# A change to a kernel

A Trainium2 kernel in raw Bass. Each change is traced through the code before it is run; then its result is given, and at the end why.

## The inputs

From the reference program:

~~~python
D_MODEL = 1024
BATCH = 1
SEQ = 256
DEPTH = 2
N_EVEN = (DEPTH + 1) // 2
N_ODD = DEPTH // 2
EPS = 1e-6
LRU_WIDTH = D_MODEL // 2
LRU_BLOCKS = 8
LRU_BLOCK = LRU_WIDTH // LRU_BLOCKS
CONV_W = 4
LRU_C = 8.0
FOX_HEADS = 8
FOX_HEAD_DIM = (D_MODEL // 2) // FOX_HEADS
FOX_WIDTH = FOX_HEADS * FOX_HEAD_DIM
Q_BLOCK = 128
EVEN_SPLITS = [LRU_WIDTH, 2 * LRU_WIDTH, 2 * LRU_WIDTH + FOX_WIDTH, 2 * LRU_WIDTH + 2 * FOX_WIDTH, 2 * LRU_WIDTH + 3 * FOX_WIDTH]
EVEN_IN = 2 * LRU_WIDTH + 3 * FOX_WIDTH + FOX_HEADS
GLA_HEADS = 4
GLA_DK = (D_MODEL // 2) // GLA_HEADS
GLA_DV = D_MODEL // GLA_HEADS
GLA_RANK = 16
GLA_TAU = 16.0
GLA_CHUNK = 64
GLA_KW = GLA_HEADS * GLA_DK
GLA_VW = GLA_HEADS * GLA_DV
ODD_SPLITS = [GLA_KW, 2 * GLA_KW, 2 * GLA_KW + GLA_VW, 2 * GLA_KW + 2 * GLA_VW]
ODD_IN = 2 * GLA_KW + 2 * GLA_VW + GLA_RANK
D_FF = 2816
N_EXPERTS = 8
TOP_K = 2
D_FF_EXPERT = 3584
N_MIXERS = 4
GROUP_W = D_MODEL // N_MIXERS
HEAD_DIM = 64
FFN_RESID = 0.5
SC_WIDTH = 3
def setup_inputs(seed=0):
    out = dict(first_inputs(seed))
    for name, value in second_inputs(seed + 1).items():
        if name != "x":
            out[name + "_2"] = value
    return out
def setup_inputs(seed=0):
    import zlib
    import numpy as np
    out = dict(_drawn_inputs(seed))
    spreads = {}
    factors = {'ev_ga_b': 8.0,
     'ev_gx_b': 8.0,
     'ev_f_b': 84.68,
     'od_gate_b': 8.159,
     'rk_k_a_2': 32.498,
     'od_head_norm': 2.757}
    for name, (base, spread) in spreads.items():
        noise = np.random.default_rng([zlib.crc32(name.encode()), seed]).standard_normal(out[name].shape)
        drawn = base * np.exp(spread * noise) if base else spread * noise
        out[name] = __import__('jax').numpy.asarray(drawn.astype(out[name].dtype))
    for name, factor in factors.items():
        out[name] = (out[name] * factor).astype(out[name].dtype)
    return out
~~~

## The kernel

This version passes the check below. Parts that the changes do not touch are left out, as marked.

~~~python
import math
from contextlib import ExitStack
import concourse.bass as bass
from concourse import mybir
F32 = mybir.dt.float32
F32R = mybir.dt.float32r
ALU = mybir.AluOpType
ACT = mybir.ActivationFunctionType
AX = mybir.AxisListType
P = 128
S = 256
TT = S // P
D = 1024
KT = D // P
# ... lines 15 to 46 left out
def build(nc, A, out):
    ctx = ExitStack()
    with ctx:
        ctx.enter_context(nc.allow_non_contiguous_dma(reason="small parameter rows"))
# ... lines 51 to 102 left out
        XHI, XLO = X2[:, :, 0, :], X2[:, :, 1, :]
# ... lines 104 to 119 left out
        ROWS = sb("rows", [P, 3, P])
# ... lines 121 to 144 left out
        BANKS = ctx.enter_context(nc.psum_tensor("bank", [P, 8, 512], F32))
        BANK = [BANKS[:, i, :] for i in range(8)]
# ... lines 147 to 152 left out
        hid_ready gate_lo gate_sum gate_ready up_lo rx_mm rx_made hid_made h_ready y_ready ssq_ready root_of_ssq y_ssq y_gained y_mean root_of_y diag_ready tp_ready xhi_ready x_ready ident_ready first_tp first_ready consts_ready cols_tp cols_ready
# ... lines 154 to 156 left out
        conv_ready gates_mm sig_ready aexp_ready lru_ready evhi_ready pn_ready root_in root_ready spx_ready spe_ready small_ready cum_ready cumev_ready
# ... lines 158 to 189 left out
            rows_of(f"mix_pre{l}", vec(A["mix_pre_g_2"][l]), 0)
            rows_of(f"ffn2_pre{l}", vec(A["ffn2_pre_g_2"][l]), 0)
        rows_of("head_norm", vec(A["od_head_norm"][0]), 0)
        rows_of("lam", vec(A["ev_lambda"][0]), 0)
        rows_of("conv_w", A["ev_conv_w"][0].rearrange("t (k p) -> (t k) p", p=P), 0)
        rows_of("conv_b", vec(A["ev_conv_b"][0]), 0)
        rows_of("ga_b", vec(A["ev_ga_b"][0]), 0)
        rows_of("gx_b", vec(A["ev_gx_b"][0]), 0)
        for l in range(2):
            for n, src in (("sc_conv_w", None), ("rk_mu", None), ("rk_w0", None), ("rk_a0", None), ("rk_k_k", None),
                           ("rk_k_a", None), ("rk_r_k", None), ("rk_ln_w", None), ("rk_ln_b", None),
                           ("cm_conv_w", None), ("cm_conv_b", None), ("cm_ln_w", None), ("cm_ln_b", None)):
                a = A[n + "_2"][l]
                if n in ("sc_conv_w", "cm_conv_w"):
                    a = a.rearrange("t (k p) -> (t k) p", p=P)
                elif n == "rk_r_k":
                    a = a.rearrange("(k x) d -> k (x d)", x=2)
                else:
                    a = vec(a)
                rows_of(f"{n}{l}", a, 1 + l)
        rows_of("gate_b", vec(A["od_gate_b"][0]), 1)
        FIRST_ROWS, FIRST_COLS = SIL[0:KT, 0, 0:P], SIL[:, 1, 0:KT]
        def col(name, i=0):
            if name == "norm_mix0":
                return FIRST_COLS[:, i:i + 1]
            tile, r = row_at[name]
            return COLS[:, tile, r + i:r + i + 1]
        def colr(name, n):
            tile, r = row_at[name]
            return COLS[:, tile, r:r + n]
        c = Carve()
        GA, GX = c(4, P), c(4, P)
        FB = c(8)
        EV_KEEP = c.at
        XR = c(4, S + 4)
        YR, Q, KZ = c(4, S), c(4, S), c(8, S)
        V = c(2, 512)
        XC, RG, IG, AE, TH = c(4, S), c(4, S), c(4, S), c(4, S), c(4, S)
        FLT = c(S, parts=8)
        SPX, SPE, SPN, SPR, SPS, SPP, SP = (c(20) for _ in range(7))
        c.at += -(ARENA_AT // 4 + c.at) % 128
        CTQ, CTK = (nc.alloc_sbuf_tensor_at(name, [P, S], F32R, offset=ARENA_AT + 4 * (c.at + at))
                    for name, at in (("ctq", 0), ("ctk", S)))
        CTH = nc.alloc_sbuf_tensor_at("cth", [P, 8, S], F32R, offset=ARENA_AT + 4 * (ARENA_W - 2 * D))
        c.at += 2 * S
        EYER, MASKR = (nc.alloc_sbuf_tensor_at(name, [P, P], F32R, offset=ARENA_AT + 4 * (c.at + at))
                       for name, at in (("eyer", 0), ("maskr", P)))
        c.at += 2 * P
        LFP = c(TT, P)
        HEAD = c(8)
# ... lines 240 to 246 stand in the diff
        RTP = [nc.alloc_sbuf_tensor_at(f"rt{part}", [P, KT, NE], F32R, offset=ARENA_AT + 4 * (c.at + i * KT * NE))
               for i, part in enumerate(("hi", "lo"))]
        c.at += 2 * KT * NE
        LOGT = c(S, parts=NE)
        c.at += (XHI_AT - ARENA_AT - 4 * c.at) % 512 // 4
        MOE_OVER = c.at
        OQ, OK, OV, OG = c(4, S), c(4, S), c(2, D), c(2, D)
        LRT = c(S, parts=16)
        GXX, GE, BC_, EB, ENB = c(4, S), c(4, S), c(4, S), c(4, S), c(4, S)
        KSR = c(2, 512)
        SCT = c(2, 512)
        ST = c(4, 256)
        MOE_END = c.at
        GATES = c(TT, NE)
        LOGITS, TOP, EQ1, EQ2 = c(TT, NE), c(TT, NE), c(TT, NE), c(TT, NE)
        GSM = c(TT, 8)
        SDEC = c(4, 4)
        ON = ARENA[:, MOE_OVER:MOE_OVER + 2 * D].rearrange("p (t d) -> p t d", t=TT)
        MSK, POS = c(TT, NE), c(TT, NE)
        FLAG = c(8)
        FLAG_I = FLAG[0:1, 0:1].bitcast(mybir.dt.int32)
        over = [MOE_OVER]
        def rounded(name, *dims):
            n = math.prod(dims)
            t_ = nc.alloc_sbuf_tensor_at(name, [P, *dims], F32R, offset=ARENA_AT + 4 * over[0])
            over[0] += n
            assert over[0] <= MOE_END
            return t_
        XG = [[rounded(f"xg{b}{part}", KT, 2 * P) for part in ("hi", "lo")] for b in range(2)]
        PSEL = rounded("psel", TT, NE, P)
        PSELT = rounded("pselt", NE, S)
        YEH, YEL = rounded("yeh", D), rounded("yel", D)
        HNH, HNL = ([part[:, 4 * t:4 * t + 4, :] for t in range(TT)] for part in (XHI, XLO))
        SILG, HIDG, HIDGHI, HIDGLO = (x[:, :, :].rearrange("p a b -> p (a b)") for x in (SIL, HID, HIDHI, HIDLO))
        c.at = over[0] = MOE_OVER
        DSIL, DHID = c(TT, GW), c(TT, GW)
        over[0] = c.at
        DHIDHI, DHIDLO = rounded("dhidhi", TT, GW), rounded("dhidlo", TT, GW)
        N_GROUPS = NE * GROUPS
        def m_chunk(G, i):
            return MOE["c0"] + (i if G == 0 else 12 * G - 4 + i)
        c = Carve(ARENA_W)
        UPW = c(256)
        SGW = c(4, P)
        SGB = c(P, parts=4)
        SGG, SGBB = c(256), c(256)
        ID2 = c(64)
        GB, GC, XA = c(2, S), c(2, S), c(2, S + 4)
        UU, VR = c(2, S), c(2, S)
        Z1, Z2 = c(2, S), c(2, S + 32)
# ... lines 297 to 347 left out
        def _(sp):
# ... lines 349 to 356 left out
            def rows(w, at_):
# ... lines 358 to 361 left out
            for ph in plan:
# ... lines 363 to 367 left out
                elif ph["kind"] == "out":
                    for i, kt in enumerate(ph.get("order", range(KT))):
                        load(c0 + i, (c0 + i) % RING, rows(ph["w"], kt * P))
                elif ph["kind"] == "moe":
                    for G in range(N_GROUPS + 1):
# ... lines 373 to 379 left out
                        if G > 0:
                            e, g = divmod(G - 1, GROUPS)
                            for j in range(4):
                                c_ = m_chunk(G, (8 if G < N_GROUPS else 0) + j)
                                load(c_, c_ % RING, rows(ph["w2"][e], g * GW + j * P))
                else:
# ... lines 386 to 394 left out
                    load(c0 + 4, (c0 + 4) % RING, rows(w2, 0))
                    with sp.Fori(1, F // 2) as i:
                        b = c0 + 6 * i - 1
                        w13(0, 2 * i, b, c0 + 5)
                        load(b + 2, (c0 + 7) % RING, rows(w2, (2 * i - 1) * P))
                        w13(0, 2 * i + 1, b + 3, c0 + 8)
                        load(b + 5, (c0 + 10) % RING, rows(w2, (2 * i) * P))
                    load(c0 + 3 * F - 1, (c0 + 3 * F - 1) % RING, rows(w2, (F - 1) * P))
# ... lines 403 to 411 left out
        def _(pool):
# ... lines 413 to 455 left out
            for c in range(2):
                b = slice(64 * c, 64 * c + 64)
                link(nc.gpsimd.tensor_copy(MASKS[b, 6, :], IDENT[b, b]))
                link(nc.gpsimd.tensor_tensor(MASKS[b, 7, :], UPPER[b, b], IDENT[b, b], ALU.subtract))
# ... lines 460 to 509 left out
        def _(pe):
# ... lines 511 to 516 left out
            def x_wait(first, kt):
                if first:
                    pe.wait_ge(s["x_ready"], nxt("x_ready"))
            def unit(ph, u, lo=0, hi=KT, banks=None, bank_unused=False):
                row, n, pieces = ph["units"][u]
                q = ph["q0"] + u
                if lo == 0 and not bank_unused:
                    wait(pe, "bank_free", q if banks else q - 1)
                for i, _, k0, kn in pieces:
                    c_ = ph["c0"] + i
                    wh, wl = (w[:, c_ % RING, 0:kn * n].rearrange("p (k n) -> p k n", k=kn) for w in (WHI, WLO))
                    for kt in range(max(k0, lo), min(k0 + kn, hi)):
# ... lines 529 to 532 left out
                        for t in range(TT if row else 1):
                            for a, (w, x) in enumerate(((wh, XHI), (wh, XLO), (wl, XHI))):
# ... lines 535 to 543 left out
            def up(c_, slot, q, qb, first, n):
                wait(pe, "bank_free", q - 1)
                for half in range(2):
# ... lines 547 to 554 left out
                    def by_low(start, stop):
                        for kt in range(KT):
                            mm_ = mm(bank[:, 0:S], wl[:, kt, :], XHI[:, kt, :], start=(start and kt == 0),
                                     stop=(stop and kt == KT - 1), skip_group_check=True)
                        return mm_
                    if first and half == 0:
                        for kt in range(KT):
                            pe.wait_ge(s["xhi_ready"], nxt("xhi_ready"))
                            mm(bank[:, 0:S], wl[:, kt, :], XHI[:, kt, :], start=(kt == 0), stop=False,
                               skip_group_check=True)
                            pe.wait_ge(s["x_ready"], nxt("x_ready"))
# ... lines 566 to 612 left out
            def moe_dense():
                def up(c_, slot, prior):
                    if not (isinstance(prior, int) and prior == 0):
                        pe.wait_ge(s["m_hidlo"], 2 * prior)
                    for i in range(8):
                        pe.wait_ge(s["lo_ready"], c_ + i + 1)
                        wh, wl = halves(slot + i)
                        for kk in range(2):
                            kt = 2 * (i % 4) + kk
                            for t in range(TT):
                                ts = slice(t * P, (t + 1) * P)
                                for a, (x, w) in enumerate(((XHI, wh), (XHI, wl), (XLO, wh))):
# ... lines 625 to 664 left out
            def moe_sparse():
# ... lines 666 to 675 left out
                def combine(bank, e, t, h):
                    hs = slice(h * 512, (h + 1) * 512)
# ... lines 678 to 700 left out
                def up_half(G, half):
                    e = G // GROUPS
                    xh, xl = XG[(e // 2) % 2]
                    slots = slice((e % 2) * P, (e % 2 + 1) * P)
# ... lines 705 to 828 left out
            def even_mixer(pr, ou):
                q0 = pr["q0"]
                def u(k, lo=0, hi=KT):
                    unit(pr, k, lo, hi)
# ... lines 833 to 846 left out
                pe.wait_ge(s["small_ready"], 1)
                mm(BANK[2][:, 0:P], LFP[:, 0, :], UPPER[:, :], start=True, stop=True)
                mm(BANK[2][:, P:S], LFP[:, 0, :], ONES[:, :], start=True, stop=False)
                mm(BANK[2][:, P:S], LFP[:, 1, :], UPPER[:, :], start=False, stop=True).then_inc(s["cum_ready"], 1)
                for k in range(6, 10):
                    u(k)
                pe.wait_ge(s["cols_ready"], 1)
                pe.wait_ge(s["conv_ready"], 1)
                for w, b in ((GA, 4), (GX, 6)):
                    for i in range(4):
                        last = mm(BANK[b + i // 2][:, (i % 2) * S:(i % 2 + 1) * S], w[:, i, :], XC[:, i, :],
                                  start=True, stop=True)
                    last.then_inc(s["gates_mm"], 1)
                for k in range(10, 13):
                    u(k)
                pe.wait_ge(s["loads_done"], 16 * N_LOADS)
                pe.wait_ge(s["consts_ready"], 2)
                pe.wait_ge(s["sig_ready"], 8)
                turn_columns(1, 3)
                x_at = nxt("x_ready", KT) - KT
                def out_part(kt, t):
                    c_ = ou["c0"] + kt
                    if t == 0:
                        wait(pe, "lo_ready", c_ + 1)
                        pe.wait_ge(s["x_ready"], x_at + kt + 1)
                    wh, wl = WHI[:, c_ % RING, :], WLO[:, c_ % RING, :]
                    for a, (x, w) in enumerate(((XHI, wh), (XHI, wl), (XLO, wh))):
                        for h in range(2):
                            last = mm(YB[t][h][:, :], x[:, kt, t * P:(t + 1) * P], w[:, h * 512:(h + 1) * 512],
                                      start=(kt == 0 and a == 0), stop=(kt == KT - 1 and a == 2))
                    if t == TT - 1:
                        last.then_inc(s["chunk_used"], 1)
                    elif kt == KT - 1:
                        last.then_inc(s["y_ready"], 1)
                def scores(v):
                    h, t = v // 2, v % 2
                    n = (t + 1) * P
                    wait(pe, "prob_ready", v - 1)
                    wait(pe, "bank_free", pr["q0"] + 12 + 2 * (h // 2))
                    mm(BANK[2 + t][:, 0:n], CTH[:, h, t * P:(t + 1) * P], CTK[:, 0:n], start=True, stop=False,
                       skip_group_check=True)
                    mm(BANK[2 + t][:, t * P:n], EYER[:, :], MASKR[:, :], start=False, stop=False, skip_group_check=True)
                    mm(BANK[2 + t][:, 0:n], Q[:, h // 2, t * P:(t + 1) * P], KZ[:, h, 0:n],
                       start=False, stop=True, skip_group_check=True).then_inc(s["score_ready"], 1)
                def turn_probs(v):
                    t = v % 2
                    pe.wait_ge(s["pn_ready"], v + 1)
                    wait(pe, "probt_copied", v - 1 if v <= 8 else v)
                    bank = BANK[4 + t] if v < 8 else BANK[1]
                    for b in range(t + 1):
                        last = tr(bank[:, b * P:(b + 1) * P], PR[:, t, b * P:(b + 1) * P], IDENT[:, :])
# ... lines 898 to 909 stand in the diff
                scores(0)
                scores(1)
                u(13)
                for v in range(16):
                    if v == 0:
                        u(14)
                        pe.wait_ge(s["cols_ready"], 2)
                    elif v < 7:
                        u(15 + (v - 1) // 2, (v - 1) % 2 * KT // 2, ((v - 1) % 2 + 1) * KT // 2)
                    elif v > 7:
                        if v == 8:
                            pe.wait_ge(s["probt_copied"], 8)
                        if v == 12:
                            pe.wait_ge(s["x_ready"], x_at + 6)
                        out_part((v - 8) % 4, (v - 8) // 4)
                    if v + 2 < 16:
                        scores(v + 2)
                    turn_probs(v)
                    if v:
                        values(v - 1)
                out_part(4, 0)
                values(15)
                out_part(4, 1)
                for kt in range(5, KT):
                    for t in range(TT):
                        out_part(kt, t)
            def odd_mixer(pr, ou):
                q0 = pr["q0"]
                def u(k, lo=0, hi=KT, banks=None):
                    unit(pr, k, lo, hi, banks)
                u(0)
                u(1)
                pe.wait_ge(s["bank_free"], q0 + 1)
                pe.wait_ge(s["router_ready"], 32)
                for i in range(4):
                    last = mm(BANK[6 + i // 2][:, (i % 2) * S:(i % 2 + 1) * S], GW2[:, i * P:(i + 1) * P], LRT[:, :],
                              start=True, stop=True)
                last.then_inc(s["gate_mm"], 1)
                for k in range(2, 9):
                    u(k)
                unit(pr, 9, bank_unused=True)
                pe.wait_ge(s["kdec_ready"], 1)
                for t in range(TT):
                    for h in range(4):
                        last = tr(BANK[6 + t][:, h * P:(h + 1) * P], GXX[:, h, t * P:(t + 1) * P], IDENT[:, :])
                last.then_inc(s["kstp_ready"], 1)
                pe.wait_ge(s["bank_free"], q0 + 9)
                for t in range(TT):
                    for h in range(4):
                        last = mm(BANK[t][:, h * P:(h + 1) * P], ENB[:, h, t * P:(t + 1) * P],
                                  EB[:, h, t * P:(t + 1) * P], start=True, stop=True)
# ... lines 961 to 1011 left out
                x_at = nxt("x_ready", KT) - KT
                for kt in range(KT):
# ... lines 1014 to 1019 left out
                    pe.wait_ge(s["x_ready"], x_at + kt + 1)
                    wh, wl = WHI[:, c_ % RING, :], WLO[:, c_ % RING, :]
                    for t in range(TT):
                        for a, (x, w) in enumerate(((XHI, wh), (XHI, wl), (XLO, wh))):
# ... lines 1024 to 1029 left out
            def router():
                for kt in range(KT):
                    pe.wait_ge(s["x_ready"], nxt("x_ready"))
                    for a, (w, x) in enumerate(((0, XHI), (1, XHI), (0, XLO))):
# ... lines 1034 to 1047 left out
            def hybrid(l, pr, ou):
                R = range
                q0 = pr["q0"]
                def u(k, lo=0, hi=KT):
                    unit(pr, k, lo, hi)
                def heads(h):
                    return 64 * (h % 2), h // 2, slice(h * P, (h + 1) * P), slice(h * 64, (h + 1) * 64)
# ... lines 1055 to 1092 left out
                def block(c):
                    return slice(64 * c, 64 * c + 64)
                def pairs(lh, rh, n, whole):
                    for par in R(2):
# ... lines 1097 to 1099 left out
                        for t in R(TT):
                            for hp in R(2):
# ... lines 1102 to 1105 left out
                                else:
                                    for c in R(2):
                                        ts = slice(t * P + 64 * c, t * P + 64 * c + 64)
# ... lines 1109 to 1214 left out
                def chunk(n):
                    return n // 2, slice(64 * (n % 2), 64 * (n % 2) + 64)
# ... lines 1217 to 1265 left out
                for n in R(1, 4):
                    for h in R(4):
                        o, i, _, _ = heads(h)
                        ts = slice(n * 64, (n + 1) * 64)
# ... lines 1270 to 1278 left out
                for pos, kt in enumerate(MIX_ORDER):
# ... lines 1280 to 1300 left out
                    for t in R(TT):
                        for a, (x, w) in enumerate(((XHI, wh), (XHI, wl), (XLO, wh))):
# ... lines 1303 to 1339 left out
        def _(act):
# ... lines 1341 to 1344 left out
            def split_hi(c_, slot, n=1024):
# ... lines 1346 to 1348 left out
                nc.scalar.copy(WHI[:, slot, 0:n], RAW[:, slot, 0:n]).then_inc(s["hi_ready"], 1)
# ... lines 1350 to 1371 left out
            def gain(name):
                for b in range(4):
                    act.wait_ge(s["tp_ready"], nxt("tp_ready"))
                    for j in range(2):
                        kt = 2 * b + j
                        af(XHI[:, kt, :], BANK[4 + b][:, j * S:(j + 1) * S], ACT.Copy, scale=col(name, kt))\
                            .then_inc(s["xhi_ready"], 1)
            def ffn(ph, m=0, T=None, n=S):
# ... lines 1380 to 1391 left out
                def gate_lo(t_, m_):
                    b = (qs + t_) % 2
                    act.wait_ge(s["chunk_used"], cs + (3 * t_ if t_ else 1) + 6 * m_)
                    nc.scalar.copy(GATE_LO[:, b, :], BANK[2 * b][:, S:2 * S]).then_inc(s["gate_lo"], 1)
                def up_lo(t_, m_):
                    b = (qs + t_) % 2
                    act.wait_ge(s["chunk_used"], cs + (3 * t_ + 1 if t_ else 2) + 6 * m_)
                    nc.scalar.copy(UP_LO[:, b, :], BANK[2 * b + 1][:, S:2 * S]).then_inc(s["up_lo"], 1)
# ... lines 1400 to 1425 left out
            def moe_dense():
# ... lines 1427 to 1432 left out
                def turned(n):
                    for t in range(TT):
                        act.wait_ge(s["d_tp"], 2 * n + t + 1)
                        nc.scalar.copy(DHIDHI[:, t, :], BANK[t][:, :]).then_inc(s["m_hidhi"], 1)
                act.wait_ge(s["hnl_ready"], TT)
                for b in range(4):
                    act.wait_ge(s["m_tp"], b + 1)
                    for j in range(2):
                        kt = 2 * b + j
                        af(XHI[:, kt, :], BANK[4 + b][:, j * S:(j + 1) * S], ACT.Copy, scale=col("norm_ffn1", kt))\
# ... lines 1443 to 1465 left out
            def moe_sparse():
                naux = [0]
                def aux(G, half):
                    e, g = divmod(G, GROUPS)
                    u = 2 * (g - 1) + half
                    if g in (1, 2):
                        naux[0] += 1
                        if e == 0:
                            act.wait_ge(s["aux_mm"], naux[0])
                            nc.scalar.copy(PSELT[:, 2 * u:2 * u + 2, :],
                                           BANK[7][:, :].rearrange("p (e n) -> p e n", e=2)).then_inc(s["aux_free"], 1)
                    elif g >= 3 and e % 2 == 1 and e < NE - 1:
                        naux[0] += 1
                        if u < 8:
                            act.wait_ge(s["aux_mm"], naux[0])
                            nc.scalar.copy(XG[((e + 1) // 2) % 2][0][:, 2 * (u - 4):2 * (u - 4) + 2, :],
                                           BANK[7][:, :].rearrange("p (k n) -> p k n", k=2))\
                                .then_inc(s["aux_free"], 1)
                def hidden_hi(G):
                    act.wait_ge(s["m_tp"], G + 1)
                    nc.scalar.copy(HIDGHI, BANK[6][:, :]).then_inc(s["m_hidhi"], 1)
# ... lines 1487 to 1497 left out
                def expert_out(e, used):
                    act.wait_ge(s["chunk_used"], used)
                    for h in range(2):
                        nc.scalar.copy(YEH[:, h * 512:(h + 1) * 512], BANK[4 + h][:, :]).then_inc(s["yeh_ready"], 1)
                top[0] = MOE["c0"] + LEAD
                for u in range(4):
                    act.wait_ge(s["rows_done"], u + 1)
                    nc.scalar.copy(XG[0][0][:, 2 * u:2 * u + 2, :],
# ... lines 1506 to 1517 left out
                nc.scalar.copy(YEH[:, 0:512], BANK[4][:, :]).then_inc(s["yeh_ready"], 1)
                act.wait_ge(s["chunk_used"], m_chunk(N_GROUPS, 3) + 1)
                nc.scalar.copy(YEH[:, 512:1024], BANK[5][:, :]).then_inc(s["yeh_ready"], 1)
                load_root()
                ahead(m_chunk(N_GROUPS, 3), LEAD, end)
            def post(ph):
                for t in range(TT):
# ... lines 1525 to 1528 left out
                    for h in range(2):
                        if h:
                            act.wait_ge(s["y_gained"], nxt("y_gained", 2) - 1)
                        af(XLO[:, 4 * t + 2 * h:4 * t + 2 * h + 2, :], YB[t][h][:, :].rearrange("p (a b) -> p a b", a=2),
                           ACT.Square, scale=ROOT_D[t] if ph["kind"] == "ffn" else D ** -0.5,
                           accum_out=STAT[:, 4 + 2 * h + t:5 + 2 * h + t]).then_inc(s["y_ssq"], 1)
                        if t == TT - 1:
                            act.wait_ge(s["y_mean"], nxt("y_mean"))
                            af(STAT[:, 18 + h:19 + h], STAT[:, 8 + h:9 + h], ACT.Sqrt).then_inc(s["root_of_y"], 1)
            def even_mixer(pr, ou):
                c0, q0, oc = pr["c0"], pr["q0"], ou["c0"]
                def evict(u, dst, func, scale=1.0):
                    act.wait_ge(s["chunk_used"], c0 + u + 4)
                    act.wait_ge(s["bank_free"], q0 + u)
                    af(dst, BANK[(q0 + u) % 2][:, 0:S], func, scale=scale).then_inc(s["bank_free"], 1)
                def evict_keys(u):
                    act.wait_ge(s["chunk_used"], c0 + u + 4)
                    act.wait_ge(s["bank_free"], q0 + u)
                    for x in range(2):
                        last = af(KZ[64 * x:64 * x + 64, u - 11 + x, :], BANK[(q0 + u) % 2][64 * x:64 * x + 64, 0:S], ACT.Copy)
                    last.then_inc(s["bank_free"], 1)
                for i in range(5):
                    ahead(c0 + i)
                act.wait_ge(s["chunk_used"], c0 + 5)
                act.wait_ge(s["bank_free"], q0 + 1)
                for t in range(TT):
                    last = nc.scalar.copy(V[:, t, :], row_bank(q0 + 1, 512, t))
                last.then_inc(s["bank_free"], 1)
                ahead(c0 + 5)
                ahead(c0 + 6)
                act.wait_ge(s["spx_ready"], 1)
                af(SPE[:, :], SPN[:, :], ACT.Exp).then_inc(s["spe_ready"], 1)
                ahead(c0 + 7)
                ahead(c0 + 8)
                for i in range(4):
                    ahead(c0 + 9 + i)
                    evict(6 + i, YR[:, i, :], ACT.Gelu_apprx_tanh)
                for n, (g, name, b) in enumerate(((RG, "ga_b", 4), (IG, "gx_b", 6))):
                    act.wait_ge(s["gates_mm"], n + 1)
                    for i in range(4):
                        af(g[:, i, :], BANK[b + i // 2][:, (i % 2) * S:(i % 2 + 1) * S], ACT.Sigmoid,
                           bias=col(name, i)).then_inc(s["sig_ready"], 1)
                ahead(c0 + 13)
                evict(10, Q[:, 0, :], ACT.Copy, 64 ** -0.5)
                act.wait_ge(s["sig_ready"], 8)
                for i in range(4):
                    af(AE[:, i, :], RG[:, i, :], ACT.Exp, scale=SPR[:, i:i + 1]).then_inc(s["aexp_ready"], 1)
                ahead(c0 + 14)
                evict_keys(11)
                for i in range(4):
                    af(TH[:, i, :], RG[:, i, :], ACT.Tanh, scale=SPS[:, i:i + 1]).then_inc(s["aexp_ready"], 1)
                load_root()
                evict(12, Q[:, 1, :], ACT.Copy, 64 ** -0.5)
                ahead(c0 + 15)
                act.wait_ge(s["root_in"], 1)
                af(TH[:, :, :], TH[:, :, :], ACT.Sqrt).then_inc(s["root_ready"], 1)
                def hi(kt, src):
# ... lines 1586 to 1595 stand in the diff
                    wait(act, "pv_ready", v - 1)
                    bank = BANK[4 + t] if v < 8 else BANK[1]
                    nc.scalar.copy(PT[:, t, 0:t + 1, :], bank[:, 0:(t + 1) * P].rearrange("p (b q) -> p b q", b=t + 1))\
                        .then_inc(s["probt_copied"], 1)
                def exps(v):
                    t, n = v % 2, (v % 2 + 1) * P
                    act.wait_ge(s["logit_ready"], v + 1)
                    wait(act, "probt_ready", v - 1)
                    af(PR[:, t, 0:n], BANK[2 + t][:, 0:n], ACT.Exp, bias=AMX[:, v:v + 1],
                       accum_out=ASUM[:, v:v + 1]).then_inc(s["prob_ready"], 1)
                exps(0)
                exps(1)
                evict_keys(13)
                ahead(c0 + 16)
                for v in range(16):
                    if v == 0:
                        evict(14, Q[:, 2, :], ACT.Copy, 64 ** -0.5)
                    if v == 2:
                        evict_keys(15)
                    if v == 4:
                        evict(16, Q[:, 3, :], ACT.Copy, 64 ** -0.5)
                    if v == 6:
                        evict_keys(17)
                    copy(v)
                    if v + 2 < 16:
                        exps(v + 2)
                    if v in (0, 3, 5, 6):
                        ahead(c0 + {0: 17, 3: 18, 5: 19, 6: 20}[v])
                    if v == 6:
                        act.wait_ge(s["lru_ready"], 1)
                        for kt in range(2):
                            hi(kt, YR[:, kt, :])
                    if v == 7:
                        for kt in (2, 3):
                            hi(kt, YR[:, kt, :])
                    if v in (8, 9):
                        hi_heads(v - 8)
                    if v == 12:
                        hi_heads(2)
                    if v in (8, 10, 11):
                        ahead(oc + {8: 0, 10: 1, 11: 2}[v])
                    if v > 12:
                        ahead(oc + v - 10)
                ahead(oc + 6)
                hi_heads(3)
                ahead(oc + 7)
                load_root()
            def odd_mixer(pr, ou):
                c0, q0, oc = pr["c0"], pr["q0"], ou["c0"]
                def evict(u, dst):
                    act.wait_ge(s["chunk_used"], c0 + u + 1)
                    act.wait_ge(s["bank_free"], q0 + u)
                    nc.scalar.copy(dst, BANK[(q0 + u) % 2][:, 0:S]).then_inc(s["bank_free"], 1)
# ... lines 1649 to 1682 left out
                for t in range(TT):
                    last = nc.scalar.copy(KSR[:, t, :], BANK[6 + t][:, :])
# ... lines 1685 to 1714 left out
            def gain_part(name, b):
                act.wait_ge(s["tp_ready"], nxt("tp_ready"))
                for j in range(2):
                    kt = 2 * b + j
                    af(XHI[:, kt, :], BANK[b][:, j * S:(j + 1) * S], ACT.Copy, scale=col(name, kt))\
                        .then_inc(s["xhi_ready"], 1)
            def router():
                act.wait_ge(s["score_ready"], 17)
                for t in range(TT):
                    act.wait_ge(s["hng_ready"], t + 1)
                    nc.scalar.copy(HNH[t], quarters(HN[:, t, :])).then_inc(s["hnh_ready"], 1)
                act.wait_ge(s["spx_ready"], 2)
                af(GSM[:, :, 2], GSM[:, :, 1], ACT.Exp).then_inc(s["spe_ready"], 1)
            def hybrid(l, pr, ou):
# ... lines 1729 to 1756 left out
                nc.scalar.copy(GG.rearrange("p a b -> p (a b)"), BANK[4][:, :]).then_inc(s["up_ready"], 1)
# ... lines 1758 to 1770 left out
                nc.scalar.copy(RB.rearrange("p a b -> p (a b)"), BANK[2][:, :]).then_inc(s["row_out"], 1)
                act.wait_ge(s["mix_tp"], 7 * l + 3)
                nc.scalar.copy(RHSA[:, :, :, 64:P], BANK[3][:, :].rearrange("p (t h j) -> p t h j", t=TT, h=4))\
                    .then_inc(s["row_out"], 1)
                act.wait_ge(s["mix_tp"], 7 * l + 4)
                nc.scalar.copy(RK.rearrange("p a b -> p (a b)"), BANK[5][:, :]).then_inc(s["row_out"], 1)
                evict(7, Z2[:, 0, 32:S + 32], ACT.Sigmoid)
                ahead(c0 + 8)
                for t in R(TT):
                    act.wait_ge(s["mix_tp"], 7 * l + t + 5)
                    nc.scalar.copy(XX[:, t, :], BANK[2 + t][:, 0:256]).then_inc(s["x0_ready"], 1)
                ahead(c0 + 9)
                evict(8, Z2[:, 1, 32:S + 32], ACT.Sigmoid)
                for lv in R(1, 6):
                    if lv > 1:
                        for t in R(TT):
                            act.wait_ge(s["t1_mm"], 10 * l + 2 * (lv - 1) + t + 1)
                            nc.scalar.copy(T1[t][:, :], BANK[2 + t][:, 0:256]).then_inc(s["t1_ready"], 1)
                    ahead(c0 + 9 + lv)
                    for t in R(TT):
                        act.wait_ge(s["xx_mm"], 10 * l + 2 * (lv - 1) + t + 1)
                        if lv < 5:
                            nc.scalar.copy(XX[:, t, :], BANK[4 + 2 * t][:, 0:256]).then_inc(s["inv_ready"], 1)
                        nc.scalar.copy(XT[:, t, :], BANK[5 + 2 * t][:, 0:256]).then_inc(s["inv_ready"], 1)
                    if lv == 3:
                        act.wait_ge(s["chunk_used"], last_of(11) + 1)
                        act.wait_ge(s["bank_free"], q0 + 11)
                        nc.scalar.copy(VR[:, :, :], BANK[(q0 + 11) % 2][:, :].rearrange("p (t d) -> p t d", t=TT))\
# ... lines 1799 to 1806 left out
                nc.scalar.copy(RHSA[:, :, :, 0:64], BANK[5][:, :].rearrange("p (t h j) -> p t h j", t=TT, h=4))\
# ... lines 1808 to 1810 left out
                nc.scalar.copy(UW[:, 0, :, :], BANK[2][:, :].rearrange("p (h j) -> p h j", h=4)).then_inc(s["uw0_ready"], 1)
# ... lines 1812 to 1814 left out
                def hi(kt, n, src):
                    nc.scalar.copy(XHI[:, kt:kt + n, :], src).then_inc(s["mixhi_ready"], 1)
                act.wait_ge(s["chunk_used"], last_of(19) + 1)
                act.wait_ge(s["uu_ready"], l + 1)
                hi(2, 2, UU[:, :, :])
                act.wait_ge(s["bank_free"], q0 + 20)
                hi(0, 2, GB[:, :, :])
# ... lines 1822 to 1831 left out
                hi(6, 2, Z1[:, :, :])
                ahead(oc + 2)
                ahead(oc + 3)
                for i in R(2):
                    act.wait_ge(s["yc_ready"], 2 * l + i + 1)
                    hi(4 + i, 1, YO[:, i:i + 1, :])
# ... lines 1838 to 1877 left out
        def _(dve):
# ... lines 1879 to 1886 left out
            def split_lo(slot, n=1024):
                V_.tensor_tensor(WLO[:, slot, 0:n], RAW[:, slot, 0:n], WHI[:, slot, 0:n].bitcast(F32), ALU.subtract)\
# ... lines 1889 to 1894 left out
            def split_x(src, a, b, inc=0):
                link(V_.tensor_copy(XHI[:, a:b, :], src))
                ins = V_.tensor_tensor(XLO[:, a:b, :], src, XHI[:, a:b, :].bitcast(F32), ALU.subtract)
                if inc:
                    ins.then_inc(s["x_ready"], inc)
# ... lines 1900 to 1941 left out
            def gain(name):
                for b in range(4):
                    dve.wait_ge(s["xhi_ready"], nxt("xhi_ready", 2))
                    for j in range(2):
                        kt = 2 * b + j
                        V_.scalar_tensor_tensor(XLO[:, kt, :], BANK[4 + b][:, j * S:(j + 1) * S], col(name, kt),
                                                XHI[:, kt, :].bitcast(F32), ALU.mult, ALU.subtract)\
                            .then_inc(s["x_ready"], 1)
            def ffn(ph, m=0, T=None, n=S):
# ... lines 1951 to 1964 left out
                def hidden(j, m_):
# ... lines 1966 to 1976 left out
                    V_.tensor_tensor(HIDLO[:, b, 0:n], HID[:, b, 0:n], HIDHI[:, b, 0:n].bitcast(F32), ALU.subtract)\
# ... lines 1978 to 2006 left out
            def moe_dense():
# ... lines 2008 to 2012 left out
                def turned(n):
                    for t in range(TT):
                        dve.wait_ge(s["m_hidhi"], 2 * n + t + 1)
                        V_.tensor_tensor(DHIDLO[:, t, :], BANK[t][:, :], DHIDHI[:, t, :].bitcast(F32), ALU.subtract)\
                            .then_inc(s["m_hidlo"], 1)
                for kt in range(KT):
                    dve.wait_ge(s["xgh_ready"], 2 * (kt // 2) + 2)
                    V_.scalar_tensor_tensor(XLO[:, kt, :], BANK[4 + kt // 2][:, (kt % 2) * S:(kt % 2 + 1) * S],
                                            col("norm_ffn1", kt), XHI[:, kt, :].bitcast(F32), ALU.mult, ALU.subtract)\
# ... lines 2022 to 2044 left out
            def moe_sparse():
# ... lines 2046 to 2050 left out
                def add_expert(bank, e, t, h):
                    hs = slice(h * 512, (h + 1) * 512)
# ... lines 2053 to 2069 left out
                def hidden_lo(G):
                    dve.wait_ge(s["m_hidhi"], G + 1)
                    V_.tensor_tensor(HIDGLO, BANK[6][:, :], HIDGHI.bitcast(F32), ALU.subtract)\
# ... lines 2073 to 2084 left out
                def expert_out(e):
                    for h in range(2):
                        dve.wait_ge(s["yeh_ready"], 2 * e + h + 1)
                        V_.tensor_tensor(YEL[:, h * 512:(h + 1) * 512], BANK[4 + h][:, :],
                                         YEH[:, h * 512:(h + 1) * 512].bitcast(F32), ALU.subtract)\
# ... lines 2090 to 2128 left out
            def post(ph, resid):
# ... lines 2130 to 2134 left out
                for t in range(TT):
                    y_wait(ph, t)
                    for h in (1, 0):
                        if h == 0:
                            dve.wait_ge(s["y_ssq"], nxt("y_ssq"))
                        hs = slice(h * 512, (h + 1) * 512)
# ... lines 2141 to 2167 left out
            def even_mixer(pr, ou):
# ... lines 2169 to 2207 left out
                for half in range(2):
                    cols = slice(half * P, (half + 1) * P)
# ... lines 2210 to 2219 left out
                        w = col("conv_w", 4 * j + i)
                        if j == 0:
                            last = V_.tensor_scalar(XC[:, i, :], x, w, col("conv_b", i), ALU.mult, ALU.add)
                        else:
                            last = V_.scalar_tensor_tensor(XC[:, i, :], x, w, XC[:, i, :], ALU.mult, ALU.add)
                    if j < 3:
                        link(last)
                last.then_inc(s["conv_ready"], 1)
                dve.wait_ge(s["conv_ready"], 1)
                dve.wait_ge(s["cum_ready"], 1)
                V_.tensor_scalar(CTK[0:64, :], BANK[2][0:64, 0:S], -1.0, None, ALU.mult)
                link(V_.tensor_copy(CTQ[64:128, :], BANK[2][64:128, 0:S]))
                V_.scalar_tensor_tensor(CTK[32:40, :], BANK[2][32:40, 0:S], -1.0, CTK[32:40, :].bitcast(F32),
                                        ALU.mult, ALU.subtract)
                V_.tensor_tensor(CTQ[96:104, :], BANK[2][96:104, 0:S], CTQ[96:104, :].bitcast(F32), ALU.subtract)\
                    .then_inc(s["cumev_ready"], 1)
                dve.wait_ge(s["cumev_ready"], 1)
                squares = flat_(XR)[:, 0:4 * S]
                for j in range(3):
                    ahead(c0 + 10 + j)
                for h in range(8):
                    last = V_.tensor_scalar(CTH[:, h, :], CTQ[:, :].bitcast(F32), HEAD[:, h:h + 1], None, ALU.mult)
                last.then_inc(s["cumev_ready"], 1)
                dve.wait_ge(s["sig_ready"], 8)
                link(V_.tensor_tensor(flat_(IG), flat_(IG), flat_(XC), ALU.mult))
                ahead(c0 + 13)
                dve.wait_ge(s["aexp_ready"], 4)
                link(V_.tensor_tensor(squares, flat_(AE), flat_(AE), ALU.mult))
                ahead(c0 + 14)
                dve.wait_ge(s["cols_tp"], 2)
                for t in (1, 2):
                    last = V_.tensor_copy(COLS[:, t, :], BANK[6 - t][:, 0:P])
                last.then_inc(s["cols_ready"], 1)
                dve.wait_ge(s["cols_ready"], 2)
                dve.wait_ge(s["aexp_ready"], 8)
                V_.scalar_tensor_tensor(flat_(TH), squares, 1.0, flat_(TH), ALU.add, ALU.mult)\
                    .then_inc(s["root_in"], 1)
                def row_max(v):
                    t, n = v % 2, (v % 2 + 1) * P
                    dve.wait_ge(s["score_ready"], v + 1)
                    V_.tensor_reduce(AMX[:, v:v + 1], BANK[2 + t][:, 0:n], AX.X, ALU.max, negate=True)\
                        .then_inc(s["logit_ready"], 1)
                def normalized(v):
                    t, n = v % 2, (v % 2 + 1) * P
                    dve.wait_ge(s["prob_ready"], v + 1)
                    link(V_.reciprocal(AREC[:, v:v + 1], ASUM[:, v:v + 1]))
                    V_.tensor_scalar(PR[:, t, 0:n], PR[:, t, 0:n], AREC[:, v:v + 1], None, ALU.mult)\
                        .then_inc(s["pn_ready"], 1)
                def lo(kt, src):
                    dve.wait_ge(s["evhi_ready"], kt + 1)
# ... lines 2270 to 2281 stand in the diff
                normalized(0)
                for v in range(16):
                    if v + 1 < 16:
                        normalized(v + 1)
                    if v + 2 < 16:
                        row_max(v + 2)
                    if v == 0:
                        dve.wait_ge(s["root_ready"], 1)
                        link(V_.tensor_tensor(flat_(IG), flat_(IG), flat_(TH), ALU.mult))
                    if v in (1, 3, 6, 7, 8):
                        ahead(c0 + {1: 16, 3: 17, 6: 18, 7: 19, 8: 20}[v])
                    if v in (2, 4):
                        for i in (v - 2, v - 1):
                            last = V_.tensor_tensor_scan(XC[:, i, :], AE[:, i, :], IG[:, i, :], 0.0, ALU.mult, ALU.add)
                        link(last)
                    if v == 5:
                        dve.wait_ge(s["bank_free"], q0 + 10)
                        V_.tensor_tensor(flat_(YR), flat_(YR), flat_(XC), ALU.mult).then_inc(s["lru_ready"], 1)
                        dve.wait_ge(s["lru_ready"], 1)
                    if v == 7:
                        lo(0, YR[:, 0, :])
                        lo(1, YR[:, 1, :])
                    if v == 8:
                        lo(2, YR[:, 2, :])
                        lo(3, YR[:, 3, :])
                    if v in (9, 10):
                        lo_heads(v - 9)
                    if v == 12:
                        lo_heads(2)
                    if v in (10, 11, 12):
                        ahead(oc + v - 10)
                    if v > 12:
                        ahead(oc + v - 10)
                ahead(oc + 6)
                lo_heads(3)
                ahead(oc + 7)
                dve.wait_ge(s["x_ready"], 16)
                mark("mixer_done")
            def odd_mixer(pr, ou):
                c0, q0, oc = pr["c0"], pr["q0"], ou["c0"]
                ahead(c0)
                dve.wait_ge(s["chunk_used"], c0 + 1)
                V_.tensor_copy(LRT[:, :], BANK[q0 % 2][0:16, 0:S]).then_inc(s["bank_free"], 1)
                ahead(c0 + 1)
                dve.wait_ge(s["router_ready"], 32)
                link(V_.tensor_copy(RTP[0][:, :, :], RT))
                link(V_.tensor_tensor(RTP[1][:, :, :], RT, RTP[0][:, :, :].bitcast(F32), ALU.subtract))
                ahead(c0 + 2)
                dve.wait_ge(s["gate_mm"], 1)
                for i in range(4):
# ... lines 2332 to 2341 left out
                link(V_.scalar_tensor_tensor(flat_(GE), flat_(GXX), 0.0, flat_(GE), ALU.min, ALU.subtract))
                link(V_.tensor_tensor_scan(flat_(BC_), RESET[:, :], flat_(GE), 0.0, ALU.mult, ALU.add))
                b16 = flat_(BC_).rearrange("p (c j) -> p c j", j=64)
                V_.tensor_tensor(flat_(GXX).rearrange("p (c j) -> p c j", j=64),
                                 b16[:, :, 63:64].broadcast_to([P, 16, 64]), b16, ALU.subtract)\
# ... lines 2347 to 2383 left out
                for t in range(TT):
# ... lines 2385 to 2388 left out
                    for h in range(2):
                        hs = slice(h * 256, (h + 1) * 256)
# ... lines 2391 to 2412 left out
            def gain_part(name, b):
                dve.wait_ge(s["xhi_ready"], nxt("xhi_ready", 2))
                for j in range(2):
                    kt = 2 * b + j
                    V_.scalar_tensor_tensor(XLO[:, kt, :], BANK[b][:, j * S:(j + 1) * S], col(name, kt),
                                            XHI[:, kt, :].bitcast(F32), ALU.mult, ALU.subtract)\
                        .then_inc(s["x_ready"], 1)
            def router():
# ... lines 2421 to 2429 left out
                def lo_rows(t):
                    dve.wait_ge(s["hnh_ready"], t + 1)
                    V_.tensor_tensor(HNL[t], quarters(HN[:, t, :]), HNH[t].bitcast(F32), ALU.subtract)\
# ... lines 2433 to 2441 left out
                V_.tensor_tensor(GSM[:, :, 1], GSM[:, :, 3], GSM[:, :, 0], ALU.subtract).then_inc(s["spx_ready"], 1)
# ... lines 2443 to 2476 left out
            def hybrid(l, pr, ou):
# ... lines 2478 to 2489 left out
                def shifted(dst, src, i, n):
                    link(V_.tensor_tensor(dst, src[:, :, 3:S + 3], src[:, :, 4:S + 4], ALU.subtract))
# ... lines 2492 to 2509 left out
                V_.tensor_tensor(flat_(PPV), flat_(CB), flat_(SGW_), ALU.subtract).then_inc(s["pc_ready"], 1)
# ... lines 2511 to 2515 left out
                for i in R(2):
                    last = V_.tensor_scalar(KP[:, i, :], AV[:, i, :], 1.0, col(f"rk_k_a{l}", i), ALU.subtract, ALU.mult)
# ... lines 2518 to 2587 left out
                def rows_norm(k):
# ... lines 2589 to 2598 left out
                    elif k == 1:
                        for t in R(TT):
                            last = V_.tensor_scalar(VR[:, t, :], VR[:, t, :], VAG[:, 2 * t:2 * t + 1], NT[:, t:t + 1],
                                                    ALU.subtract, ALU.mult)
# ... lines 2603 to 2630 left out
                rows = BANK[4][:, :].rearrange("p (h i) -> p h i", h=8)
                link(V_.tensor_reduce(NX, rows, AX.X, ALU.add))
                link(V_.tensor_scalar(NT, NX, -1.0 / 64, None, ALU.mult))
                V_.tensor_tensor(heads8(RV), rows, NT.rearrange("p (h i) -> p h i", i=1).broadcast_to([P, 8, 64]), ALU.add)\
# ... lines 2635 to 2705 left out
                def lo(kt, n, src, k):
                    dve.wait_ge(s["mixhi_ready"], 5 * l + k)
                    V_.tensor_tensor(XLO[:, kt:kt + n, :], src, XHI[:, kt:kt + n, :].bitcast(F32), ALU.subtract)\
                        .then_inc(s["mix_ready"], 1)
                lo(2, 2, UU[:, :, :], 1)
                lo(0, 2, GB[:, :, :], 2)
# ... lines 2712 to 2727 left out
                lo(6, 2, Z1[:, :, :], 3)
# ... lines 2729 to 2733 left out
                for i in R(2):
                    dve.wait_ge(s["yc_ready"], 2 * l + i + 1)
                    lo(4 + i, 1, YO[:, i:i + 1, :], 4 + i)
# ... lines 2737 to 2817 left out
~~~

## The check

Each version is built for the chip and then run in the instruction-level simulator with its race detector on. The run must end, and the outputs must be finite and agree with the reference within bounds. A version can fail by a data race, a semaphore race, a deadlock, NaN or inf, wrong values, a read of memory that it has not written, or a refusal by the build. The simulator fills memory that was never written with NaN and refuses most reads of bytes that still belong to an earlier tile.

## Change 1, to the kernel above

~~~diff
--- before.py
+++ after.py
@@ -240,7 +240,7 @@
         PR = c(2, S)
         PT = c(2, 2, P)
         AMX, ASUM, AREC = c(16), c(16), c(16)
-        PVB = (BANK[6], BANK[7], BANK[0], BANK[0])
+        PVB = (BANK[6][:, 0:S], BANK[7][:, 0:S], BANK[0][:, 0:S], BANK[0][:, S:2 * S])
         c = Carve()
         GW2 = c(512, parts=16)
         RT = c(KT, NE)
@@ -898,12 +898,12 @@
                     last.then_inc(s["probt_ready"], 1)
                 def values(v):
                     h, t = v // 2, v % 2
-                    o = S * (h % 2) + t * P
+                    o = 64 * (h % 2)
                     pe.wait_ge(s["probt_copied"], v + 1)
                     if v == 12:
                         pe.wait_ge(s["x_ready"], x_at + 7)
                     for b in range(t + 1):
-                        last = mm(PVB[h // 2][:, o:o + P], V[:, b, h // 2 * P:(h // 2 + 1) * P],
+                        last = mm(PVB[h // 2][o:o + 64, t * P:(t + 1) * P], V[:, b, h * 64:(h + 1) * 64],
                                   PT[:, t, b, :], start=(b == 0), stop=(b == t))
                     last.then_inc(s["pv_ready"], 1)
                 pe.wait_ge(s["cumev_ready"], 2)
@@ -1586,10 +1586,7 @@
                     nc.scalar.copy(XHI[:, kt, :], src).then_inc(s["evhi_ready"], 1)
                 def hi_heads(p):
                     act.wait_ge(s["pv_ready"], 4 * p + 4)
-                    for x in range(2):
-                        rows = slice(64 * x, 64 * x + 64)
-                        last = nc.scalar.copy(XHI[rows, 4 + p, :], PVB[p][rows, x * S:(x + 1) * S])
-                    last.then_inc(s["evhi_ready"], 1)
+                    hi(4 + p, PVB[p])
                 def copy(v):
                     t = v % 2
                     act.wait_ge(s["probt_ready"], v + 1)
@@ -2270,12 +2267,7 @@
                     V_.tensor_tensor(XLO[:, kt, :], src, XHI[:, kt, :].bitcast(F32), ALU.subtract)\
                         .then_inc(s["x_ready"], 1)
                 def lo_heads(p):
-                    dve.wait_ge(s["evhi_ready"], 4 + p + 1)
-                    for x in range(2):
-                        rows = slice(64 * x, 64 * x + 64)
-                        last = V_.tensor_tensor(XLO[rows, 4 + p, :], PVB[p][rows, x * S:(x + 1) * S],
-                                                XHI[rows, 4 + p, :].bitcast(F32), ALU.subtract)
-                    last.then_inc(s["x_ready"], 1)
+                    lo(4 + p, PVB[p])
                 row_max(0)
                 row_max(1)
                 ahead(c0 + 15)
~~~

### Trace

1. The hunks in order.
- Setup: `PVB` changes from four whole banks to four [128, 256] views: bank 6 columns 0:256, bank 7 columns 0:256, bank 0 columns 0:256 and bank 0 columns 256:512.
- PE `values`: the output shrinks from 128 partitions × 128 columns to partitions `o:o+64` × columns `t*P:(t+1)*P`, with `o = 64*(h%2)`. The stationary operand shrinks from 128 to 64 columns of `V`.
- ACT `hi_heads`: two half-partition copies become one call `hi(4 + p, PVB[p])`.
- DVE `lo_heads`: a wait and two half-partition subtracts become `lo(4 + p, PVB[p])`.

2. Is each output element the right head? `V = c(2, 512)` holds eight heads of 64 columns. The old stationary slice took 128 columns of a pair, and the readers kept partitions 64x to 64x+63 of column half x. Head h therefore landed on partitions 64*(h%2) onwards, computed from V columns h//2*128 + 64*(h%2) = 64h. The new slice `h * 64:(h + 1) * 64` is exactly those columns, written to `o:o + 64`. For v=0 (h=0, t=0): partitions 0:64, columns 0:128. For v=3 (h=1, t=1): partitions 64:128, columns 128:256. For v=15 (h=7, t=1): partitions 64:128, view columns 128:256, which are bank 0 columns 384:512. Values agree.

3. Is the matmul legal? The contraction is 128 partitions, starting at 0 for both `V[:, b, ...]` and `PT[:, t, b, :]`; M is 64, N is 128. The output starts at partition 0 or 64. The Trainium skill's tensor engine page takes the column tile from the output's start partition, with 0/32/64/96 allowed, and the row tile from the operands' start. Here that gives (0, 0) or (0, 64). The output is 128 fp32 columns, inside one bank. The body of `mm` is left out, so how it passes a tile position is not visible; nothing printed forbids this shape.

4. Do `start` flags damage other partial sums? For t=1 the matmuls are b=0 with start and b=1 without, issued back to back in one loop. The start at v=1 clears bits for columns 0:128 of the same quadrants, where v=0 has already stopped; the PSUM page says bits are cleared and data is kept. The accumulation b=1 meets bits set by b=0 on its own columns 128:256. Heads 0 and 1 now share columns but occupy quadrants 0–1 and 2–3, and regions are per bank × quadrant, so v=2 does not touch head 0's bits. In bank 0, pair 3's starts clear pair 2's bits, but no accumulation remains in pair 2. Sums are safe.

5. Is everything read by the wider readers written? `hi` copies all 128 partitions × 256 columns. `act.wait_ge(s["pv_ready"], 4 * p + 4)` remains. For p=0 it demands v=0..3: (partitions 0:64, columns 0:128), (0:64, 128:256), (64:128, 0:128), (64:128, 128:256). These tile the view completely. For p=3 it demands 16, and v=12..15 tile bank 0 columns 256:512 in the same way. No unwritten byte is read.

6. Waits that went with the removed blocks. `lo_heads` dropped `dve.wait_ge(s["evhi_ready"], 4 + p + 1)`. The printed `lo` has `dve.wait_ge(s["evhi_ready"], kt + 1)` and kt = 4+p, which is the same number. `hi` ends in `.then_inc(s["evhi_ready"], 1)` and `lo` in `.then_inc(s["x_ready"], 1)`. The old code incremented once per pair, on the last of two instructions; the new code increments once on the only one. Counts run 1..4 from YR, then 5, 6, 7, 8. The final `dve.wait_ge(s["x_ready"], 16)` keeps its total contribution.

7. PSUM conflicts in bank 0: can PE write pair 3 while pair 2 is being read? The columns are now disjoint, but a collision is by bank × quadrant, so order still matters. `values(12)` keeps `pe.wait_ge(s["x_ready"], x_at + 7)`. The seventh increment is `lo_heads(2)`, after kt 0..3 and pairs 0 and 1; it is on the DVE subtract itself, which waited for ACT's copy through `evhi_ready` 7. Both reads are complete. Within pair 3 the readers wait for `pv_ready` 16.

8. Could ACT and DVE read the same bank together? DVE's `lo` for a pair follows that pair's `evhi_ready`, attached to the ACT copy. ACT's next PV read is of another pair: pairs 0 and 1 are in banks 6 and 7, and `hi_heads(3)` needs `pv_ready` 16, which follows `values(12)`'s wait of step 7. Pairs 2 and 3 are thereby apart.

9. Do banks 6 and 7 get reused early? The `YB` mapping is left out. The second token half's `out_part` first runs at v=12 behind `pe.wait_ge(s["x_ready"], x_at + 6)`, i.e. after `lo_heads(0)` and `lo_heads(1)`; the new single subtract carries that increment, so the guard still covers all its reads.

10. Could the merged calls block? PE at v=12 needs six `x_ready` increments: DVE reaches `lo_heads(1)` at v=10, after ACT's `hi_heads(1)` at v=9, which needs `pv_ready` 8, from `values(7)` in PE's trip 8. For `values(12)` in trip 13, `hi_heads(2)` needs `pv_ready` 12, supplied by `values(11)` in trip 12. ACT's `copy(12)` precedes it and needs `turn_probs(12)`, also in PE's trip 12. No cycle appears.

11. Operand shapes: `PVB[p]` is [128, 256], matching `XHI[:, kt, :]` and `XLO[:, kt, :]`. The DVE subtract has one PSUM input and one SBUF input, and the output is SBUF, which is allowed. The ACT copy reads PSUM into SBUF.

12. Weighing: no fault was followed to a failure. The riskiest new access is pair 3's write beside pair 2 in bank 0, closed by `pe.wait_ge(s["x_ready"], x_at + 7)`. The remaining uncertainty is the unseen `mm` helper with a 64-column output at partition 64. The forecast is that the version passes.

Verdict before the run: it passes the check (chance of passing: 91 in 100).

### Result

The version passed the check. It also gave the right result on a Trainium2 chip.

## Why change 1 passed

A near version failed with a data race:

~~~text
PsumBankConflict: PSUM bank conflict (core 0): Activation READ(bank) and the earlier PE WRITE(bank) both use PSUM bank 0, partitions 0-31, and nothing orders them: the earlier instruction is PE instruction #624 and engine Activation is only synchronized with PE instructions through #612.
Prior Instruction I-3011 :  PE Matmult wait:S[probt_copied]>=13 out=[dt.float32@bank_set+256:[[4096, 64], [1, 128]]] in=[dt.float32@arena_set+14352:[[19696, 128], [1, 128]], dt.float32@arena_set+6552:[[19696, 128], [1, 64]]] start_tensor_calc=True stop_tensor_calc=True tile_size=(128, 64) tile_position=(0, 0)  update:S[pv_ready]++1
[cut]
~~~

From that version to this one:

~~~diff
--- before.py
+++ after.py
@@ -901,4 +901,6 @@
                     o = 64 * (h % 2)
                     pe.wait_ge(s["probt_copied"], v + 1)
+                    if v == 12:
+                        pe.wait_ge(s["x_ready"], x_at + 7)
                     for b in range(t + 1):
                         last = mm(PVB[h // 2][o:o + 64, t * P:(t + 1) * P], V[:, b, h * 64:(h + 1) * 64],
~~~

The place most easily broken is bank 0, which holds pairs 2 and 3. After the change pair 3 writes columns 256:512 and no longer touches pair 2's columns. A PSUM conflict, however, is decided by bank and quadrant, as the Trainium skill's PSUM page states, so separate columns do not help. Without a wait, v=12 could write partitions 0:64 of bank 0 while ACT and DVE are still reading pair 2 there.

The line that keeps it right is `pe.wait_ge(s["x_ready"], x_at + 7)` under `if v == 12:`. The seventh increment belongs to the subtract of `lo_heads(2)`, which had waited for `evhi_ready` 7 from the ACT copy, so both reads are over. The same line stood in the kernel before the change.

The near version lacks it. Its message names a PE matmul waiting on `probt_copied` ≥ 13, so v=12, writing at `bank_set+256` over 64 partitions and 128 columns, which fits `PVB[3]` for head 6, t=0. The Activation read is not printed; it is likely the `hi_heads(2)` copy, whose wait is `pv_ready` 12 and leaves v=12 unordered. The earlier `x_at + 6` reaches only `lo_heads(1)`.

The trace in hindsight. The outcome was reached by the right cause. Step 7 decided it: disjoint columns do not excuse bank 0, and `x_at + 7` covers both reads of pair 2.

Step 1 is false in "four whole banks": the old tuple held four entries but three banks, 6, 7 and 0, with `BANK[0]` twice.

Step 3 rested on the left-out body of `mm`. The near message shows `tile_size=(128, 64) tile_position=(0, 0)` for head 6, and the passing run settles the outputs at partition 64. Step 9 rested on the left-out `YB` mapping; the pass found no conflict there.

To carry over. When results that shared a PSUM bank are moved to disjoint columns of it, check that a wait still orders each new write after every other engine's read of that bank and quadrant, because columns do not separate them.
